# A change to a kernel

A Trainium2 kernel in raw Bass. Each change is traced through the code before it is run; then its result is given, and at the end why.

## The inputs

From the reference program:

~~~python
D_MODEL = 2048
BATCH = 1
SEQ = 256
DEPTH = 2
HEAD_DIM = 128
GRID_W = 64
BLOCK = 128
EPS = 1e-6
A_HEADS = 8
NA_ROWS = 8
NA_COLS = 16
B_Q_HEADS = 8
B_KV_HEADS = 2
AXIAL_THETA = 10000.0
C_Q_HEADS = 12
C_KV_HEADS = 4
C_WINDOW = 128
C_SIDE_BLOCKS = -(-C_WINDOW // BLOCK)
D_DILATIONS = ((128, 1), (512, 4), (2048, 16))
D_GROUPS = len(D_DILATIONS)
D_SLOTS = 4
D_Q_HEADS = D_GROUPS * D_SLOTS
ROPE_THETA = 500000.0
ROPE_DIMS = HEAD_DIM // 4
FFN_HIDDEN = ((-(-8 * D_MODEL // 3)) + 255) // 256 * 256
N_EVEN = (DEPTH + 1) // 2
N_ODD = DEPTH // 2
AB_IN = (3 * A_HEADS + B_Q_HEADS + 2 * B_KV_HEADS) * HEAD_DIM
AB_OUT = (A_HEADS + B_Q_HEADS) * HEAD_DIM
CD_IN = (C_Q_HEADS + 2 * C_KV_HEADS + D_Q_HEADS + 2 * D_SLOTS) * HEAD_DIM
CD_OUT = (C_Q_HEADS + D_SLOTS) * HEAD_DIM
kernel_name = "hybrid_natten_axial_window_dilated_encoder"
_drawn_inputs = setup_inputs
def setup_inputs(seed: int = 0) -> dict:
    key = jax.random.key(seed)
    ks = jax.random.split(key, 20)
    nrm = lambda k, shape, sc: jax.random.normal(k, shape, jnp.float32) * sc
    gain = lambda k, shape: 1.0 + 0.05 * jax.random.normal(k, shape, jnp.float32)
    return {
        "x": nrm(ks[0], (BATCH, SEQ, D_MODEL), 1.0),
        "attn_norm": gain(ks[1], (DEPTH, D_MODEL)),
        "ffn_norm": gain(ks[2], (DEPTH, D_MODEL)),
        "ab_w_in": nrm(ks[3], (N_EVEN, D_MODEL, AB_IN), D_MODEL ** -0.5),
        "ab_w_out": nrm(ks[4], (N_EVEN, AB_OUT, D_MODEL), AB_OUT ** -0.5),
        "a_q_norm": gain(ks[5], (N_EVEN, HEAD_DIM)),
        "a_k_norm": gain(ks[6], (N_EVEN, HEAD_DIM)),
        "a_rpb": nrm(ks[7], (N_EVEN, A_HEADS, 2 * NA_ROWS - 1, 2 * NA_COLS - 1), 0.5),
        "b_q_norm": gain(ks[8], (N_EVEN, HEAD_DIM)),
        "b_k_norm": gain(ks[9], (N_EVEN, HEAD_DIM)),
        "cd_w_in": nrm(ks[10], (N_ODD, D_MODEL, CD_IN), D_MODEL ** -0.5),
        "cd_w_out": nrm(ks[11], (N_ODD, CD_OUT, D_MODEL), CD_OUT ** -0.5),
        "c_q_norm": gain(ks[12], (N_ODD, HEAD_DIM)),
        "c_k_norm": gain(ks[13], (N_ODD, HEAD_DIM)),
        "c_sink": nrm(ks[14], (N_ODD, C_Q_HEADS), 0.5),
        "d_q_norm": gain(ks[15], (N_ODD, HEAD_DIM)),
        "d_k_norm": gain(ks[16], (N_ODD, HEAD_DIM)),
        "w_gate": nrm(ks[17], (DEPTH, D_MODEL, FFN_HIDDEN), D_MODEL ** -0.5),
        "w_up": nrm(ks[18], (DEPTH, D_MODEL, FFN_HIDDEN), D_MODEL ** -0.5),
        "w_down": nrm(ks[19], (DEPTH, FFN_HIDDEN, D_MODEL), FFN_HIDDEN ** -0.5),
    }
def setup_inputs(seed=0):
    import zlib
    import numpy as np
    out = dict(_drawn_inputs(seed))
    spreads = {}
    factors = {'attn_norm': 2.739,
     'a_q_norm': 5.45,
     'a_k_norm': 6.192,
     'b_q_norm': 8.0,
     'b_k_norm': 8.0,
     'c_q_norm': 8.0,
     'c_k_norm': 8.0,
     'c_sink': 8.0,
     'd_q_norm': 8.0,
     'd_k_norm': 8.0}
    for name, (base, spread) in spreads.items():
        noise = np.random.default_rng([zlib.crc32(name.encode()), seed]).standard_normal(out[name].shape)
        drawn = base * np.exp(spread * noise) if base else spread * noise
        out[name] = __import__('jax').numpy.asarray(drawn.astype(out[name].dtype))
    for name, factor in factors.items():
        out[name] = (out[name] * factor).astype(out[name].dtype)
    return out
~~~

## The kernel

This version passes the check below. Parts that the changes do not touch are left out, as marked.

~~~python
from contextlib import ExitStack
import concourse.bass as bass
from concourse import mybir
F32 = mybir.dt.float32
F32R = mybir.dt.float32r
BF16 = mybir.dt.bfloat16
ALU = mybir.AluOpType
ACT = mybir.ActivationFunctionType
AX = mybir.AxisListType
P = 128
SEQ = 256
TOK = SEQ // P
D_MODEL = 2048
FFN = 5632
DH = 128
N = 512
KC = D_MODEL // P
HC = FFN // P
XT = D_MODEL // N
HT = FFN // N
# ... lines 21 to 23 left out
RING = 4
LEAD = RING - 1
UC = 2
KU = KC // UC
assert KU % RING == 0
PAIRS = HC // 2
SEVEN = (((6, 9, 12, 15, 18), (5, 8, 11, 14)), ((6, 9, 12, 15, 18), (3, 6, 9, 12, 15, 18)))
SEVENS = [[(d, p) for d in range(2) for p in SEVEN[layer][d]] for layer in range(2)]
# ... lines 32 to 36 left out
TU = 2 * PAIRS
TWIN_END = [[[max(i for i, (tile, _) in enumerate(units) if tile == j) for j in range(2)] for units in twins]
            for twins in TWIN_UNITS]
SEVEN_END = [[2 * sevens[-1] + 1 for sevens in twins] for twins in SEVEN]
# ... lines 41 to 59 stand in the diff
COMBINE_AT = 2 * UP_SEVEN[-1] + 1 + RING
assert UP_TILES % 2 == 0
AB_TILES = [(8, "kv_b", 0), (6, "q_b", 0), (7, "q_b", 4), (0, "q_a", 0), (2, "k_a", 0), (4, "v_a", 0),
# ... lines 63 to 76 left out
OUT_UNITS = [(n, k) for half in range(2) for n in range(2) for k in range(4 * half, 4 * half + 4)]
# ... lines 78 to 143 left out
    for layer, (tiles, items, chunks) in enumerate(((AB_TILES, AB_ITEMS, AB_CHUNKS), (CD_TILES, CD_ITEMS, CD_CHUNKS))):
# ... lines 145 to 161 left out
        self.eng, self.sem, self.n = eng, sem, 0
# ... lines 163 to 166 left out
def encoder(nc, x, attn_gain, ffn_gain, ab_w_in, ab_w_out, a_gain, a_bias, b_gain, cd_w_in, cd_w_out,
            cd_gain, cd_gain_rot, sink, w_gate, w_up, w_down, ident, ident16, masks, axial, partial, out):
    ph, mixers, n_units = plan()
    with ExitStack() as ctx:
        def sb(name, shape, dt=F32, c=ctx):
            return c.enter_context(nc.sbuf_tensor(name, shape, dt))
        def sem(name):
            return ctx.enter_context(nc.semaphore(name))
# ... lines 175 to 202 left out
        with ExitStack() as norm:
            xt_hi = sb("xt_hi", [P, KC, SEQ], F32R, c=norm)
            xt_lo = sb("xt_lo", [P, KC, SEQ], F32R, c=norm)
# ... lines 206 to 209 left out
        a_raw = sb("a_raw", [P, UC, SEQ])
        s_hi = sb("s_hi", [P, 4, P], F32R)
        s_lo = sb("s_lo", [P, 4, P], F32R)
        w_raw = sb("w_raw", [P, RING, UC, N])
        w_hi = sb("w_hi", [P, RING, UC, N], F32R)
        w_lo = sb("w_lo", [P, RING, UC, N], F32R)
        stages = sb("stages", [P, 4, TOK, N])
        stage = [stages[:, k] for k in range(4)]
        with ExitStack() as down:
            rows_hi_sb = sb("rows_hi_sb", [P, 4, P], F32R, c=down)
            rows_lo_sb = sb("rows_lo_sb", [P, 4, P], F32R, c=down)
        probs = sb("probs", [P, 3, TOK, SEQ])
        turn_sb = sb("turn_sb", [P, 4, SEQ])
        with ExitStack() as mix:
# ... lines 224 to 226 left out
            with ExitStack() as cd:
                mask_c = sb("mask_c", [P, TOK, SEQ], BF16, c=cd)
# ... lines 229 to 236 stand in the diff
            kt_b = sb("kt_b", [P, 1, 4, TOK, 2, 32], c=ab)
            v_b = sb("v_b", [P, TOK, 2 * DH], c=ab)
# ... lines 239 to 260 left out
        ht_hi = sb("ht_hi", [P, HC, SEQ], F32R)
        ht_lo = sb("ht_lo", [P, HC, SEQ], F32R)
# ... lines 263 to 277 left out
        hi_ready = sem("hi_ready")
        lo_ready = sem("lo_ready")
# ... lines 280 to 316 left out
        stored = sem("stored")
        s_summed = sem("s_summed")
# ... lines 319 to 325 stand in the diff
        p1_copied = sem("p1_copied")
        combined = sem("combined")
# ... lines 328 to 332 left out
        extra_ready = sem("extra_ready")
        t2_summed = sem("t2_summed")
# ... lines 335 to 348 stand in the diff
        def only_bank(odd, which):
            return psum[:, (4 if odd else 0) + which, :]
        def plain_bank(d, j, tok):
            return bank_of(d == 0, j, tok)
# ... lines 353 to 365 stand in the diff
            return i + (layer * (UP_TILES + XT // 2) - UP_FIRST)
        def down_combination(layer, d):
            return (layer + 1) * UP_TILES + layer * XT // 2 + d
        def down_move(n):
            return mixers[0].move0 + len(mixers[0].qk_tiles) + 2 + HT + n
        def up_move(layer, i):
            return i + (mixers[layer].move0 + len(mixers[layer].qk_tiles) + 2)
        def up_unit(layer, i, idx):
            return i * UPU + (ph["up", layer]["u"] + idx)
        def turned_chunk(c):
            return turn_sb[:].rearrange("p a (t c i) -> p t a c i", t=TOK, c=4)[:, :, :, c, :]
        def twin_unit(layer, d, i):
            return ph["down", layer]["u"] + TU * d + i
# ... lines 379 to 455 left out
        def _(sp):
            def load(u, slot, src, c0, n, cols, first=False):
                if not first:
                    sp.wait_ge(lo_ready, u - RING + 1)
                rows = src[c0 * P:(c0 + n) * P, cols].rearrange("(c p) n -> p c n", p=P)
                sp.dma_start(w_raw[:, slot, 0:n, :], rows).then_inc(w_loaded[slot], 16)
            def load_first(cols):
                for c, loaded in enumerate((half_loaded, w_loaded[0])):
                    sp.dma_start(w_raw[:, 0, c, :], ab_w_in[c * P:c * P + P, cols]).then_inc(loaded, 16)
# ... lines 465 to 520 left out
            def move_probs(v):
                m = mixers[0]
                for n in range(AB_MOVED):
                    slot, use = n % 2, n // 2
                    if v == m.write_tick(n):
                        sp.wait_ge(probs_turned, n + 1)
                        if use:
                            sp.wait_ge(probs_landed[slot], 64 * use)
                        sp.dma_start(probs_dram[slot].rearrange("p b x -> p (b x)"),
                                     turned_probs(slot)).then_inc(probs_out[slot], 16)
                    if v == m.write_tick(n) + 2:
                        sp.wait_ge(probs_out[slot], 16 * (use + 1))
# ... lines 533 to 535 left out
                        for b in range(4):
                            rows = probs_dram[slot, :, b].rearrange("(a j) x -> j a x", a=4)
                            sp.dma_start(dst[32 * b:32 * b + 32], rows).then_inc(probs_landed[slot], 16)
# ... lines 539 to 618 left out
        def _(pe):
            def unit(u, slot, hi, lo, chunks, pair, use, first, last, other_banks=False):
                if isinstance(u, int) and u == 0:
                    for c, chunk in enumerate(chunks):
                        pe.wait_ge(*((half_lo, 1) if c == 0 else (lo_ready, 1)))
# ... lines 624 to 631 left out
                pe.wait_ge(lo_ready, u + 1)
# ... lines 633 to 655 left out
            def attention(layer, t):
                m = mixers[layer]
                for n, (kind, h, _, at, _) in enumerate(m.items):
                    if t == at:
# ... lines 660 to 662 left out
                        slot = 0 if kind == "d" else n % 3
# ... lines 664 to 721 left out
            for layer in range(2):
# ... lines 723 to 754 left out
                def seven_products(odd, u, slot, rows, p, sums, lows, s, rows_done, first, last):
                    a, b = slot, (slot + 1) % RING
                    t_hi_of, t_lo_of = sums[1], sums[2]
                    s_hi_of, s_lo_of = lows
                    pe.wait_ge(lo_ready, u + 1)
                    own(only_bank(odd, 0), rows, p, 0, 0, w_hi[:, a, 0, :], w_lo[:, a, 0, :], first, last)
                    mm = own(bank_of(odd, 0, 0), rows, p, 1, 0, w_hi[:, a, 1, :], w_lo[:, a, 1, :], False)
                    mm.then_inc(unit_used, 1)
                    pe.wait_ge(lo_ready, u + 2)
                    pe.wait_ge(s_ready, rows_done)
                    mm = three(bank_of(odd, 1, 0), s_hi_of[:, 3, :], s_lo_of[:, 3, :], w_hi[:, b, 1, :], w_lo[:, b, 1, :],
                               False)
                    mm.then_inc(unit_used, 1)
                    pe.wait_ge(tl_ready, s * 2 + 4)
                    for k, t, which in ((0, 0, 1), (2, 1, 3), (1, 2, 2)):
                        three(only_bank(odd, which), s_hi_of[:, k, :], s_lo_of[:, k, :], t_hi_of[:, t, :], t_lo_of[:, t, :],
                              first, last)
                    own(bank_of(odd, 0, 1), rows, p, 1, 1, t_hi_of[:, 3, :], t_lo_of[:, 3, :],
                        False).then_inc(seven_used, 1)
                def up_tile(i, odd, twin, first=False):
                    for idx, (j, p) in enumerate(UP_UNITS):
# ... lines 776 to 778 left out
                        elif idx == 0:
                            pe.wait_ge(acc_free[0], i * TOK + TOK * (pu["a"] - 1))
                            pe.wait_ge(acc_free[1], i * TOK + TOK * (pu["b"] - 1))
# ... lines 782 to 795 stand in the diff
                            for c in range(UC):
                                mm = own(bank_of(odd, j, tok), (xt_hi, xt_lo), p, c, tok, w_hi[:, idx % RING, c, :],
                                         w_lo[:, idx % RING, c, :], p == 0 and c == 0, idx == UP_END[j] and c == UC - 1)
# ... lines 799 to 808 left out
                def plain_unit(d, i, j, p):
                    if p == 0 and j == 0 and d:
                        pe.wait_ge(combined, down_combination(layer, d) + 1)
                    pe.wait_ge(lo_ready, twin_unit(layer, d, i) + 1)
                    for tok in range(TOK):
                        for c in range(UC):
                            mm = own(plain_bank(d, j, tok), (ht_hi, ht_lo), p, c, tok, w_hi[:, i % RING, c, :], w_lo[:, i % RING, c, :],
# ... lines 816 to 838 left out
        def _(act):
            def split(u, slot, n=UC, ring_full=True):
                act.wait_ge(w_loaded[slot], loads(u, slot))
                if ring_full:
                    act.wait_ge(unit_used, u - RING + 1)
                nc.scalar.activation(w_hi[:, slot, 0:n, :], w_raw[:, slot, 0:n, :], ACT.Copy).then_inc(hi_ready, 1)
# ... lines 845 to 870 left out
            def residual_hi(layer, name, n):
# ... lines 872 to 876 left out
                for half in range(2):
                    for c in range(2 * half, 2 * half + 2):
                        if moved(name, n):
                            dst = xt_hi[:, n * 4 + c, :].rearrange("p (t a i) -> p t a i", t=TOK, a=4)
                            src = residual_chunk(name, c)
                        else:
                            dst, src = chunk_of(xt_hi, n * 4, c), turn_sb[:, c, :]
                        ins = nc.scalar.activation(dst, src, ACT.Copy, scale=gain_of(gain, n * 4, c))
                    ins.then_inc(t_hi, 1)
            def store(n):
                dst = out.rearrange("(t p) n -> p t n", p=P)
                for tok in range(TOK):
                    act.wait_ge(added, TOK * n + tok + 1)
                    act.dma_start(dst[:, tok, n * N:n * N + N], stage[n % 2][:, tok, :]).then_inc(stored, 16)
            def split_lower(u, slot):
# ... lines 892 to 901 stand in the diff
                if s is not None:
                    act.wait_ge(seven_used, s + 1)
                act.wait_ge(s_summed, r + 1)
                nc.scalar.activation(high, raw, ACT.Copy).then_inc(s_hi_ready, 1)
            def twin_tiles(layer):
                for d in range(XT // 2):
                    for i, (j, p) in enumerate(TWIN_UNITS[layer][d]):
                        u = twin_unit(layer, d, i)
                        seven = p in SEVEN[layer][d]
                        if seven and j == 1:
                            split_lower(u, i % RING)
                        else:
                            split(u, i % RING)
                        if d == 0:
                            finish_last(layer, i)
                        if layer == 0:
                            if TU * d + i in SSQ_AT:
                                residual_ssq(0, "down", SSQ_AT.index(TU * d + i))
                            if TU * d + i + 1 in PARTS_AT[:2]:
                                residual_hi(0, "down", PARTS_AT.index(TU * d + i + 1))
# ... lines 922 to 928 stand in the diff
                                act.wait_ge(x_combined, 2 * layer + d)
                            nc.scalar.activation(stage[2][:, 0, :], seven_bank(d, 0), ACT.Copy).then_inc(p1_copied, 1)
# ... lines 931 to 937 left out
            def silu(layer, i, odd, twin):
                pu = ph["up", layer]
                if twin:
                    act.wait_ge(acc_free[0], i * 2 + (2 * pu["a"] + 2))
                elif i:
                    act.wait_ge(blocks_ready, up_move(layer, i - 1) + 1)
                for tok in range(TOK):
                    if not twin:
                        tok_done(0, tok, i + (pu["a"] + 1), up_unit(layer, i, UP_END[0] + 1))
                    src = stage[2][:, tok, :] if twin else bank_of(odd, 0, tok)
# ... lines 948 to 952 left out
            def hidden_hi(layer, i):
                act.wait_ge(landed, up_move(layer, i) * 64 + 64)
                for c in range(4):
                    dst = ht_hi[:, bass.ds(i * 4 + c, 1), :].rearrange("p c t -> p (c t)")
# ... lines 957 to 959 left out
            def finish_up(layer, i, odd, twin, idx, kind):
                if idx == (SILU_AT if twin else 1):
                    if isinstance(i, int) and i == 0:
                        act.wait_ge(rstd_ready, 2 * layer + 2)
                        act.wait_ge(x_stored, RES["down", layer] + 1)
                    silu(layer, i, odd, twin)
                if idx == kind[3] - 1:
                    hidden_hi(layer, i)
            def finish_last(layer, idx):
                finish_up(layer, HT - 1, False, True, idx, TENTH)
                if UPU + idx == NINTH[3] - 1:
                    hidden_hi(layer, HT - 2)
# ... lines 972 to 978 stand in the diff
                    if before is None:
                        if idx == LEAD + 2:
# ... lines 981 to 995 stand in the diff
                        nc.scalar.activation(stage[2][:, 0, :], only_bank(odd, 0), ACT.Copy).then_inc(p1_copied, 1)
            def evacuate(layer, p):
# ... lines 998 to 1002 left out
                raw = stage[m.raw_stage(p)] if kind[0] in "qk" else None
                if kind[0] in "qk" and m.qk_rank[p] > 1:
                    act.wait_ge(blocks_ready, m.move0 + m.qk_rank[p] - 1)
                for tok in range(TOK):
# ... lines 1007 to 1009 left out
                    if kind == "kv_b":
                        nc.scalar.activation(v_b[:, tok, :], acc[:, 2 * DH:], ACT.Copy)
                        nc.scalar.activation(raw[:, tok, 0:2 * DH], acc[:, 0:2 * DH], ACT.Copy).then_inc(acc_free[0], 1)
                    elif kind[0] == "v":
                        dst = {"v_a": v_a, "v_c": v_c, "v_d": v_d}[kind][:, tok, h0 * DH:h0 * DH + N]
                        nc.scalar.activation(dst, acc, ACT.Copy, scale=scale).then_inc(acc_free[0], 1)
                    else:
                        nc.scalar.activation(raw[:, tok, :], acc, ACT.Copy, scale=scale).then_inc(acc_free[0], 1)
            def scale_first():
# ... lines 1019 to 1021 left out
                raw = stage[mixers[0].raw_stage(0)]
# ... lines 1023 to 1118 left out
            for layer in range(2):
                m, pi, po, pu, pd = mixers[layer], *(ph[s, layer] for s in ("in", "out", "up", "down"))
                for p in range(len(m.tiles)):
                    for k in range(KU):
# ... lines 1123 to 1127 left out
                        if u == 0:
                            act.wait_ge(half_loaded, 16)
                            nc.scalar.activation(w_hi[:, 0, 0, :], w_raw[:, 0, 0, :], ACT.Copy).then_inc(half_hi, 1)
                            input_hi(1)
                            act.wait_ge(w_loaded[0], 16)
                            nc.scalar.activation(w_hi[:, 0, 1, :], w_raw[:, 0, 1, :], ACT.Copy).then_inc(hi_ready, 1)
# ... lines 1134 to 1157 left out
                for i in range(len(OUT_UNITS)):
                    if i == LEAD:
                        evacuate(layer, len(m.tiles) - 1)
                    split(po["u"] + i, i % RING)
# ... lines 1162 to 1169 left out
                up_tile(layer, 1, True, True, FIRST)
                up_tile(layer, 2, False, True, TWIN)
                with act.Fori(0, (UP_LAST - 4) // 2) as j:
                    up_tile(layer, j * 2 + 3, True, True, TWIN, TWIN)
                    up_tile(layer, j * 2 + 4, False, True, TWIN, TWIN)
                up_tile(layer, UP_LAST - 1, True, True, TWIN, TWIN)
                up_tile(layer, UP_LAST, False, True, NINTH, TWIN)
                twin_tiles(layer)
            act.wait_ge(stored, 16 * TOK * (XT + 1))
        @block.vector
# ... lines 1180 to 1189 stand in the diff
                else:
                    dve.wait_ge(unit_used, units)
            def fill_to_xt(hi_count, bank, chunk, gain, gain_col):
                dve.wait_ge(t_hi, hi_count)
                for c in range(2):
                    hi = xt_hi[:, bass.ds(chunk + c, 1), :].rearrange("p c t -> p (c t)")
                    lo = xt_lo[:, bass.ds(chunk + c, 1), :].rearrange("p c t -> p (c t)")
                    ins = nc.vector.scalar_tensor_tensor(out=lo, in0=t_bank(bank)[:, c, :],
                                                         scalar=gain_x[:, gain, bass.ds(gain_col + c, 1)],
                                                         in1=hi.bitcast(F32), op0=ALU.mult, op1=ALU.subtract)
# ... lines 1200 to 1229 left out
            def residual_lo(layer, name, n):
# ... lines 1231 to 1235 left out
                for half in range(2):
                    dve.wait_ge(t_hi, n * 2 + (ph[name, layer]["th"] + half + 1))
# ... lines 1238 to 1312 left out
            def up_combine(layer, i, odd):
                c = up_combination(layer, i)
                dve.wait_ge(seven_used, up_sum(layer, i, UP_QUADS - 1) + 2)
                dve.wait_ge(blocks_ready, up_move(layer, i - 1) + 1)
                dve.wait_ge(p1_copied, c + 1)
                nc.vector.tensor_tensor(up_total, only_bank(odd, 2), stage[2][:, 0, :], ALU.add).then_inc(total_ready, 1)
                dve.wait_ge(total_ready, up_rank(layer, i) + 1)
                nc.vector.tensor_tensor(stage[3][:, 0, :], only_bank(odd, 1), up_total, ALU.add)
                nc.vector.tensor_tensor(stage[2][:, 1, :], only_bank(odd, 3), up_total, ALU.add).then_inc(extra_ready, 1)
# ... lines 1322 to 1376 left out
            def query_tile_work(layer, q, p, after):
                m = mixers[layer]
                kind = m.tiles[p][1]
                raw, spare = stage[m.raw_stage(p)], stage[2]
# ... lines 1381 to 1402 left out
            def key_tile_work(layer, q, p, after):
# ... lines 1404 to 1406 left out
                raw, spare = stage[m.raw_stage(p)], stage[2]
# ... lines 1408 to 1428 left out
            def attention(layer, t):
                m = mixers[layer]
                for n in m.pv:
                    kind, h, _, _, at = m.items[n]
                    if t == at + 1:
# ... lines 1434 to 1436 left out
                        nc.vector.tensor_tensor(by_parity(ht_lo[:, c, :], kind), o_view(kind),
                                                by_parity(ht_hi[:, c, :].bitcast(F32), kind),
                                                ALU.subtract).then_inc(ot_ready, 1)
# ... lines 1440 to 1444 left out
                for n, (kind, h, at, *_) in enumerate(m.items):
# ... lines 1446 to 1496 left out
                    if t == m.exp_tick(n) + 1:
# ... lines 1498 to 1508 left out
                        slot = 0 if kind == "d" else n % 3
# ... lines 1510 to 1527 left out
            def row_sums(r, p, rows, a_of, s_of):
                pair = slice(UC * p, UC * p + UC)
                if r:
                    dve.wait_ge(s_ready, r)
                step.then(nc.vector.tensor_tensor(a_of, rows[0][:, pair, :].bitcast(F32), rows[1][:, pair, :].bitcast(F32),
                                                  ALU.add))
                a11, a12, a21, a22 = (a_of[:, c, tok * P:tok * P + P] for tok in range(TOK) for c in range(UC))
                nc.vector.tensor_tensor(s_of[:, 2, :], a21, a11, ALU.subtract)
                step.then(nc.vector.tensor_tensor(s_of[:, 0, :], a21, a22, ALU.add))
                step.then(nc.vector.tensor_tensor(s_of[:, 1, :], s_of[:, 0, :], a11, ALU.subtract))
                nc.vector.tensor_tensor(s_of[:, 3, :], a12, s_of[:, 1, :], ALU.subtract).then_inc(s_summed, 1)
            def row_lows(r, raw, high, low):
                dve.wait_ge(s_hi_ready, r + 1)
                nc.vector.tensor_tensor(low, raw, high.bitcast(F32), ALU.subtract).then_inc(s_ready, 1)
            def loads(u, slot):
                if isinstance(u, int):
# ... lines 1544 to 1562 stand in the diff
                    dve.wait_ge(th_ready, s * 2 + (half + 1))
                    two = slice(2 * half, 2 * half + 2)
                    nc.vector.tensor_tensor(low[:, two, :], raw[:, two, :], high[:, two, :].bitcast(F32),
                                            ALU.subtract).then_inc(tl_ready, 1)
            def split_lower(u, b):
                dve.wait_ge(hi_ready, u + 1)
                nc.vector.tensor_tensor(w_lo[:, b, 1, :], w_raw[:, b, 1, :], w_hi[:, b, 1, :].bitcast(F32),
                                        ALU.subtract).then_inc(lo_ready, 1)
            def up_tile(layer, i, odd, twin, before, earlier=None):
                for idx, (j, p) in enumerate(UP_UNITS):
                    u = up_unit(layer, i, idx)
                    if before is None and idx == LEAD - 1:
                        residual_add(layer, "out", XT - 1)
                    if before:
# ... lines 1577 to 1585 stand in the diff
                        if LEAD - 1 <= idx < LEAD + 3:
                            turn(layer, "out", XT - 1, idx - LEAD + 1)
# ... lines 1588 to 1603 stand in the diff
                def cols(j):
                    return slice((2 * d + j) * N, (2 * d + j) * N + N)
                dve.wait_ge(seven_used, down_sum(layer, d, SEVEN[layer][d][-1]) + 2)
# ... lines 1607 to 1619 left out
            def output_add(n):
# ... lines 1621 to 1624 left out
                for tok in range(TOK):
                    tok_done(0, tok, ph["down", 1]["a"] + n + 1, twin_unit(1, d, TWIN_END[1][d][j]) + 1)
                    nc.vector.tensor_tensor(stage[j][:, tok, :], plain_bank(d, j, tok), x_res[:, tok, n * N:n * N + N],
                                            ALU.add).then_inc(added, 1)
            def twin_tiles(layer):
                sums, rows_raw, rows_of = DOWN_T[layer], DOWN_S_RAW[layer], DOWN_S[layer]
                for d in range(XT // 2):
                    for i, (j, p) in enumerate(TWIN_UNITS[layer][d]):
                        at = TU * d + i
                        if d == 0:
                            finish_last(layer, i)
                        if layer == 1 and d == 1 and i == LEAD - 1:
                            output_add(1)
# ... lines 1638 to 1646 stand in the diff
                            if 0 <= at - ADD_AT[2] < 4:
                                turn(0, "down", 2, at - ADD_AT[2])
# ... lines 1649 to 1663 stand in the diff
                        output_add(2 * d)
                if layer == 1:
                    output_add(XT - 1)
            for layer in range(2):
                m, pi, po, pu, pd = mixers[layer], *(ph[s, layer] for s in ("in", "out", "up", "down"))
                for p in range(len(m.tiles)):
                    for k in range(KU):
# ... lines 1671 to 1674 left out
                        if layer == 0 and p == 0 and k == 0:
                            dve.wait_ge(half_hi, 1)
                            nc.vector.tensor_tensor(w_lo[:, 0, 0, :], w_raw[:, 0, 0, :], w_hi[:, 0, 0, :].bitcast(F32),
                                                    ALU.subtract).then_inc(half_lo, 1)
                            input_lo(1)
                            dve.wait_ge(hi_ready, 1)
                            nc.vector.tensor_tensor(w_lo[:, 0, 1, :], w_raw[:, 0, 1, :], w_hi[:, 0, 1, :].bitcast(F32),
                                                    ALU.subtract).then_inc(lo_ready, 1)
# ... lines 1683 to 1732 left out
        def _(pool):
# ... lines 1734 to 1757 left out
            def keep_residual(layer, name):
                if name == "out":
                    for n in range(XT):
                        wait_residual(pool, layer, name, n)
                        nc.gpsimd.tensor_copy(x_res[:, :, n * N:n * N + N], stage[0][:]).then_inc(x_stored, 1)
                    return
                with pool.Fori(0, XT) as n:
                    wait_residual(pool, layer, name, n)
                    nc.gpsimd.tensor_copy(x_res[:, :, bass.ds(n * N, N)], stage[0][:]).then_inc(x_stored, 1)
# ... lines 1767 to 1775 left out
def rope_tables(pos, dims, theta):
    import numpy as np
    half = dims // 2
# ... lines 1779 to 1843 left out
~~~

## The check

Each version is built for the chip and then run in the instruction-level simulator with its race detector on. The run must end, and the outputs must be finite and agree with the reference within bounds. A version can fail by a data race, a semaphore race, a deadlock, NaN or inf, wrong values, a read of memory that it has not written, or a refusal by the build. The simulator fills memory that was never written with NaN and refuses most reads of bytes that still belong to an earlier tile.

## Change 1, to the kernel above

~~~diff
--- before.py
+++ after.py
@@ -41,19 +41,22 @@
 assert TU % RING == 0 and all(SEVEN_END[layer][d] < TWIN_END[layer][d][0] for layer in range(2) for d in range(2))
 ADD_AT = (TU - 1, TU + LEAD - 1, TU + TWIN_END[0][1][0] + LEAD)
 SSQ_AT = tuple(at + 3 for at in ADD_AT)
-BLOCKS_AT, OUT_AT, BACK_AT, PARTS_AT = (TU - 1, TU + 13), (TU + 5, TU + 18), (TU + 10, TU + 23), (TU + 12, TU + 26, 2 * TU - 1)
+BLOCKS_AT, OUT_AT, BACK_AT, PARTS_AT = (TU - 1, TU + 16), (TU + 6, TU + 24), (TU + 12, TU + 30), (TU + 15, TU + 33, 2 * TU - 1)
 UP_PAIRS = KU
 UP_PLAIN_END = 6
 UP_UNITS = [(j, p) for p in range(UP_PLAIN_END) for j in range(2)]
 UP_UNITS += [(j, p) for j in range(2) for p in range(UP_PLAIN_END, UP_PAIRS)]
 UPU = len(UP_UNITS)
 UP_END = [max(i for i, (tile, _) in enumerate(UP_UNITS) if tile == j) for j in range(2)]
-UP_SEVEN = (2, 5)
+UP_SEVEN = (1, 3, 5)
+UP_FIRST_SEVEN = UP_SEVEN[1:]
+UP_ROWS = UP_FIRST_SEVEN + UP_SEVEN[:1]
 UP_QUADS = len(UP_SEVEN)
 UP_FIRST, UP_LAST = 1, HT - 1
 UP_TILES = UP_LAST - UP_FIRST + 1
+UP_SUMS = UP_TILES * UP_QUADS + len(UP_FIRST_SEVEN) - UP_QUADS
 GATE_AT, SILU_AT, UP_AT = 1, 3, 4
-FIRST, TWIN = (3, 11, 14, 15), (12, UPU + 1, UPU + 6, UPU + 9)
+FIRST, TWIN = (3, 11, 14, 15), (12, UPU + 1, UPU + 4, UPU + 8)
 NINTH, TENTH = (12, UPU + 1, UPU + 4, UPU + 6), (8, 14, 20, 22)
 UP_KINDS = [FIRST] + [TWIN] * (UP_TILES - 2) + [NINTH, TENTH]
 assert len(UP_KINDS) == HT
@@ -229,8 +232,8 @@
                 mask_d = sb("mask_d", [P, TOK, 2, SEQ], BF16, c=cd)
         with ExitStack() as down:
             sums_raw = sb("sums_raw", [P, 4, N], c=down)
-        up_s_hi = sb("up_s_hi", [P, UP_QUADS, 4, P], F32R)
-        up_s_lo = sb("up_s_lo", [P, UP_QUADS, 4, P], F32R)
+        up_s_hi = sb("up_s_hi", [P, 2, 4, P], F32R)
+        up_s_lo = sb("up_s_lo", [P, 2, 4, P], F32R)
         with ExitStack() as ab:
             sb("ab_pad0", [P, KC, SEQ], c=ab)
             qt_b = sb("qt_b", [P, 2, TOK, 4, P], c=ab)
@@ -319,7 +322,6 @@
         s_hi_ready = sem("s_hi_ready")
         s_ready = sem("s_ready")
         t13_summed = sem("t13_summed")
-        t24_summed = sem("t24_summed")
         th_ready = sem("th_ready")
         tl_ready = sem("tl_ready")
         seven_used = sem("seven_used")
@@ -335,14 +337,13 @@
         up_t_raw = stages[:, 0:2].rearrange("p a t n -> p (a t) n")
         up_t_hi = ht_hi[:, HC - 8:HC, :].rearrange("p c t -> p (c t)").rearrange("p (k n) -> p k n", k=4)
         up_t_lo = ht_lo[:, HC - 8:HC, :].rearrange("p c t -> p (c t)").rearrange("p (k n) -> p k n", k=4)
-        up_a_raw = probs[:, 0]
-        up_s_raw = probs[:, 1].rearrange("p t k -> p (t k)").rearrange("p (k n) -> p k n", k=4)
         up_total = probs[:, 2].rearrange("p t k -> p (t k)")
         UP_T = (up_t_raw, up_t_hi, up_t_lo)
         half_xt = [t[:, KC // 2:, :].rearrange("p c t -> p (c t)").rearrange("p (k n) -> p k n", k=4) for t in (xt_hi, xt_lo)]
         DOWN_T = ((sums_raw[:], *half_xt), (t_raw[:], t_hi_sb[:], t_lo_sb[:]))
         DOWN_A = (stage[1][:, 0, :].rearrange("p (c t) -> p c t", c=UC), a_raw[:])
         DOWN_S_RAW = (stage[1][:, 1, :].rearrange("p (k n) -> p k n", k=4), s_raw[:])
+        UP_S = [(up_s_hi[:, 0], up_s_lo[:, 0]), (up_s_hi[:, 1], up_s_lo[:, 1]), (rows_hi_sb[:], rows_lo_sb[:])]
         DOWN_S = ((rows_hi_sb, rows_lo_sb), (s_hi, s_lo))
         def bank_of(odd, j, tok):
             return psum[:, (0 if odd else 4) + 2 * j + tok, :]
@@ -353,13 +354,15 @@
         def seven_bank(d, which):
             return only_bank(d == 0, which)
         def down_sum(layer, d, p):
-            return (layer + 1) * UP_TILES * UP_QUADS + layer * len(SEVENS[0]) + SEVENS[layer].index((d, p))
+            return (layer + 1) * UP_SUMS + layer * len(SEVENS[0]) + SEVENS[layer].index((d, p))
         def up_rows(layer, q):
             return layer * (UP_QUADS + len(SEVENS[0])) + q
         def down_rows(layer, d, p):
             return up_rows(layer, UP_QUADS) + SEVENS[layer].index((d, p))
         def up_sum(layer, i, q):
-            return i * UP_QUADS + (layer * (UP_TILES * UP_QUADS + len(SEVENS[0])) - UP_FIRST * UP_QUADS + q)
+            return i * UP_QUADS + (layer * (UP_SUMS + len(SEVENS[0])) + UP_SUMS - HT * UP_QUADS + q)
+        def up_sevens(i):
+            return UP_FIRST_SEVEN if isinstance(i, int) and i == UP_FIRST else UP_SEVEN
         def up_rank(layer, i):
             return i + (layer * UP_TILES - UP_FIRST)
         def up_combination(layer, i):
@@ -782,14 +785,14 @@
                             if twin or isinstance(i, int):
                                 done = up_combination(layer, i) if twin else up_combination(layer, UP_LAST + 1)
                                 pe.wait_ge(combined, done + 1)
-                        if twin and p in UP_SEVEN:
+                        if twin and p in up_sevens(i):
                             if j == 0:
-                                q = UP_SEVEN.index(p)
-                                if q == 0:
+                                q, first_seven = UP_SEVEN.index(p), p == up_sevens(i)[0]
+                                if first_seven:
                                     pe.wait_ge(acc_free[0], i * TOK + TOK * pu["a"])
                                     pe.wait_ge(acc_free[1], i * TOK + TOK * pu["b"])
-                                seven_products(odd, u, idx % RING, (xt_hi, xt_lo), p, UP_T, (up_s_hi[:, q], up_s_lo[:, q]),
-                                               up_sum(layer, i, q), up_rows(layer, UP_QUADS), q == 0, q == UP_QUADS - 1)
+                                seven_products(odd, u, idx % RING, (xt_hi, xt_lo), p, UP_T, UP_S[UP_ROWS.index(p)],
+                                               up_sum(layer, i, q), up_rows(layer, UP_QUADS), first_seven, q == UP_QUADS - 1)
                             continue
                         pe.wait_ge(lo_ready, u + 1)
                         for tok in range(TOK):
@@ -892,10 +895,10 @@
                 act.wait_ge(w_loaded[slot], loads(u, slot))
                 act.wait_ge(unit_used, u - RING + 1)
                 nc.scalar.activation(w_hi[:, slot, 1, :], w_raw[:, slot, 1, :], ACT.Copy).then_inc(hi_ready, 1)
-            def sums_hi(s, half, sums):
+            def sums_hi(u, s, half, sums):
                 raw, high, _ = sums
                 act.wait_ge(seven_used, s + 1)
-                act.wait_ge(t13_summed if half == 0 else t24_summed, s + 1)
+                act.wait_ge(*((t13_summed, s + 1) if half == 0 else (lo_ready, u + 1)))
                 two = slice(2 * half, 2 * half + 2)
                 nc.scalar.activation(high[:, two, :], raw[:, two, :], ACT.Copy).then_inc(th_ready, 1)
             def rows_hi(r, high, raw, s):
@@ -922,7 +925,7 @@
                         if seven and j == 0:
                             rows_hi(down_rows(layer, d, p), DOWN_S[layer][0][:], DOWN_S_RAW[layer], down_sum(layer, d, p))
                             for half in range(2):
-                                sums_hi(down_sum(layer, d, p), half, DOWN_T[layer])
+                                sums_hi(u, down_sum(layer, d, p), half, DOWN_T[layer])
                         if i == SEVEN_END[layer][d] + LEAD:
                             act.wait_ge(seven_used, down_sum(layer, d, SEVEN[layer][d][-1]) + 2)
                             if d:
@@ -972,7 +975,7 @@
             def up_tile(layer, i, odd, twin, before, earlier=None):
                 for idx, (j, p) in enumerate(UP_UNITS):
                     u = up_unit(layer, i, idx)
-                    if twin and p in UP_SEVEN and j == 1:
+                    if twin and p in up_sevens(i) and j == 1:
                         split_lower(u, idx % RING)
                     else:
                         split(u, idx % RING)
@@ -981,15 +984,16 @@
                             residual_ssq(layer, "out", XT - 1)
                         if idx == LEAD + 3:
                             residual_hi(layer, "out", XT - 1)
-                        if idx in (10, 12):
-                            rows_hi(up_rows(layer, (idx - 10) // 2), up_s_hi[:, (idx - 10) // 2], up_s_raw, None)
+                        if idx in (10, 12, 14):
+                            r = (idx - 10) // 2
+                            rows_hi(up_rows(layer, r), UP_S[r][0], DOWN_S_RAW[0], None)
                     else:
                         finish_up(layer, i - 1, not odd, before != FIRST, idx, before)
                     if earlier and UPU + idx == earlier[3] - 1:
                         hidden_hi(layer, i - 2)
-                    if twin and p in UP_SEVEN and j == 0:
+                    if twin and p in up_sevens(i) and j == 0:
                         for half in range(2):
-                            sums_hi(up_sum(layer, i, UP_SEVEN.index(p)), half, UP_T)
+                            sums_hi(u, up_sum(layer, i, UP_SEVEN.index(p)), half, UP_T)
                     if twin and idx == COMBINE_AT:
                         act.wait_ge(seven_used, up_sum(layer, i, UP_QUADS - 1) + 2)
                         act.wait_ge(blocks_ready, up_move(layer, i - 1) + 1)
@@ -1180,10 +1184,13 @@
         def _(dve):
             step = Steps(dve, dve_step)
             nc.vector.memset(stage[3][:, 0, :], 0.0).then_inc(warm_ready, 1)
-            def split(u, slot, n=UC):
+            def split_seven(u, slot):
                 dve.wait_ge(hi_ready, u + 1)
-                nc.vector.tensor_tensor(w_lo[:, slot, 0:n, :], w_raw[:, slot, 0:n, :],
-                                        w_hi[:, slot, 0:n, :].bitcast(F32), ALU.subtract).then_inc(lo_ready, 1)
+                nc.vector.tensor_tensor(w_lo[:, slot], w_raw[:, slot], w_hi[:, slot].bitcast(F32), ALU.subtract)
+            def split(u, slot):
+                dve.wait_ge(hi_ready, u + 1)
+                nc.vector.tensor_tensor(w_lo[:, slot], w_raw[:, slot], w_hi[:, slot].bitcast(F32),
+                                        ALU.subtract).then_inc(lo_ready, 1)
             def tok_done(pair, tok, uses, units):
                 if tok == 0:
                     dve.wait_ge(acc_done[pair], uses)
@@ -1544,19 +1551,19 @@
                     return 16 * (u // RING + 1)
                 return u * (16 // RING) + 16 - (16 // RING) * slot
             def weight_sums(u, a, s, sums):
-                b = (a + 1) % RING
+                b = a + 1
                 raw = sums[0]
                 dve.wait_ge(w_loaded[a], loads(u, a))
                 dve.wait_ge(w_loaded[b], loads(u + 1, b))
                 dve.wait_ge(tl_ready, s * 2 + 2)
                 b12, b22 = w_raw[:, b, 0, :], w_raw[:, b, 1, :]
-                nc.vector.tensor_tensor(raw[:, 0, :], b12, w_raw[:, a, 0, :], ALU.subtract)
-                nc.vector.tensor_tensor(raw[:, 1, :], b12, b22, ALU.subtract).then_inc(t13_summed, 1)
+                b11_b22 = w_raw[:].rearrange("p r c n -> p (r c) n")[:, UC * a:UC * a + 4:3, :]
+                nc.vector.tensor_tensor(raw[:, 0:2, :], b12.unsqueeze(1).broadcast_to([P, 2, N]), b11_b22,
+                                        ALU.subtract).then_inc(t13_summed, 1)
                 dve.wait_ge(t13_summed, s + 1)
                 nc.vector.tensor_tensor(raw[:, 2, :], b22, raw[:, 0, :], ALU.subtract).then_inc(t2_summed, 1)
                 dve.wait_ge(t2_summed, s + 1)
-                nc.vector.tensor_tensor(raw[:, 3, :], w_raw[:, a, 1, :], raw[:, 2, :], ALU.subtract).then_inc(t24_summed, 1)
-                dve.wait_ge(t24_summed, s + 1)
+                nc.vector.tensor_tensor(raw[:, 3, :], w_raw[:, a, 1, :], raw[:, 2, :], ALU.subtract).then_inc(lo_ready, 1)
             def sum_lows(s, sums):
                 raw, high, low = sums
                 for half in range(2):
@@ -1577,9 +1584,11 @@
                         finish_up(layer, i - 1, not odd, before != FIRST, idx, before)
                     if earlier and UPU + idx == earlier[3]:
                         hidden_lo(layer, i - 2)
-                    if twin and p in UP_SEVEN and j == 1:
+                    if twin and p in up_sevens(i) and j == 1:
                         sum_lows(up_sum(layer, i, UP_SEVEN.index(p)), UP_T)
                         split_lower(u, idx % RING)
+                    elif twin and p in up_sevens(i):
+                        split_seven(u, idx % RING)
                     else:
                         split(u, idx % RING)
                     if before is None:
@@ -1588,16 +1597,16 @@
                         if idx == LEAD + 3:
                             residual_lo(layer, "out", XT - 1)
                             mean_square(2 * layer + 1)
-                        if idx in (10, 12):
+                        if idx in (10, 12, 14):
                             r = (idx - 10) // 2
-                            row_lows(up_rows(layer, r), up_s_raw, up_s_hi[:, r], up_s_lo[:, r])
-                        if idx in (8, 10):
+                            row_lows(up_rows(layer, r), DOWN_S_RAW[0], *UP_S[r])
+                        if idx in (8, 10, 12):
                             r = (idx - 8) // 2
-                            row_sums(up_rows(layer, r), UP_SEVEN[r], (xt_hi, xt_lo), up_a_raw, up_s_raw)
-                    if twin and j == 1 and p + 1 in UP_SEVEN:
+                            row_sums(up_rows(layer, r), UP_ROWS[r], (xt_hi, xt_lo), DOWN_A[0], DOWN_S_RAW[0])
+                    if twin and j == 0 and p in up_sevens(i):
                         if isinstance(i, int) and i == UP_FIRST:
                             dve.wait_ge(x_stored, RES["down", layer] + 1)
-                        weight_sums(u + 1, (idx + 1) % RING, up_sum(layer, i, UP_SEVEN.index(p + 1)), UP_T)
+                        weight_sums(u, idx % RING, up_sum(layer, i, UP_SEVEN.index(p)), UP_T)
                     if twin and idx == COMBINE_AT:
                         up_combine(layer, i, odd)
             def combine(layer, d):
@@ -1638,9 +1647,11 @@
                         if layer == 0 and at in ADD_AT:
                             residual_add(0, "down", ADD_AT.index(at))
                         u = twin_unit(layer, d, i)
-                        seven, next_seven = p in SEVEN[layer][d], p + 1 in SEVEN[layer][d]
-                        if not seven or j == 0:
+                        seven = p in SEVEN[layer][d]
+                        if not seven:
                             split(u, i % RING)
+                        elif j == 0:
+                            split_seven(u, i % RING)
                         if layer == 0:
                             if at in BLOCKS_AT:
                                 residual_blocks(0, "down", BLOCKS_AT.index(at))
@@ -1649,15 +1660,13 @@
                             if at in PARTS_AT:
                                 residual_lo(0, "down", PARTS_AT.index(at))
                         if seven and j == 0:
+                            weight_sums(u, i % RING, down_sum(layer, d, p), sums)
                             row_lows(down_rows(layer, d, p), rows_raw, rows_of[0][:], rows_of[1][:])
                             sum_lows(down_sum(layer, d, p), sums)
                         if seven and j == 1:
                             split_lower(u, i % RING)
-                        if next_seven:
-                            if j == 0:
-                                row_sums(down_rows(layer, d, p + 1), p + 1, (ht_hi, ht_lo), DOWN_A[layer], rows_raw)
-                            else:
-                                weight_sums(u + 1, (i + 1) % RING, down_sum(layer, d, p + 1), sums)
+                        if p + 1 in SEVEN[layer][d] and j == 0:
+                            row_sums(down_rows(layer, d, p + 1), p + 1, (ht_hi, ht_lo), DOWN_A[layer], rows_raw)
                         if i == SEVEN_END[layer][d] + LEAD:
                             combine(layer, d)
                     if layer == 1:
~~~

### Trace

1. The diff, in order.
- Constants: the residual tick lists move. `UP_SEVEN` becomes (1, 3, 5), with `UP_FIRST_SEVEN` (3, 5) and `UP_ROWS` (3, 5, 1). `UP_SUMS` is new, and `TWIN` becomes (12, UPU+1, UPU+4, UPU+8).
- `up_s_hi/lo`: the 2 is now literal, so the size is unchanged. `t24_summed` is removed.
- `up_a_raw/up_s_raw` (in `probs`) go, replaced by `DOWN_A[0]`/`DOWN_S_RAW[0]` in `stage[1]`. `UP_S[2]` is `rows_hi_sb/rows_lo_sb`.
- `down_sum` and `up_sum` are renumbered, and `up_sevens` is new.
- PE: `first_seven` and operands from `UP_S`.
- ACT: `sums_hi` waits on `lo_ready` for half 1, and a third `rows_hi` is added.
- DVE: `split_seven` has no increment. `weight_sums` moves into unit u, merges two subtractions and increments `lo_ready`. A third row sum is added.

2. Numbering. HT=11 and UP_TILES=10, so `UP_SUMS` = 30+2-3 = 29. `up_sum(0,1,1)` = 3+29-33+1 = 0, (1,2) gives 1, (2,0) gives 2 and (10,2) gives 28. `down_sum(0)` starts at 29 and has 9 entries, to 37. `up_sum(1,1,1)` = 3+38-4+1 = 38, the last is 66, and `down_sum(1)` starts at 58+9 = 67. The sequence is contiguous, so every `s+1`, `s*2+2` and `seven_used` count stays aligned. For a Fori index, `up_sevens` returns all three, which matches tiles 3 to 8 on ACT and DVE and 3 to 10 on PE.

3. Row order. Layer 0 makes r=0,1,2 for p=3,5,1, and `UP_S[UP_ROWS.index(p)]` picks the same buffers. PE waits `s_ready` ≥ `up_rows(layer, 3)`: 3, then 12+3 = 15 after nine down rows. This agrees with the increments.

4. The merged subtraction. Up sevens sit at idx 2, 6, 10, so a=2 and b=3. The slice 4:8:3 gives rows 4 and 7, which are b11 and b22. Down sevens have idx 2p (as `SEVEN_END` = 2p+1 says), so a is 0 or 2; a=0 gives rows 0 and 3. `b = a + 1` never leaves the ring. raw[0]=b12-b11 and raw[1]=b12-b22, as before. Both inputs are SBUF starting at partition 0, and the zero-step broadcast is a read. This is legal.

5. Does `lo_ready` cover `w_lo` when `split_seven` does not increment? The final subtraction on the same engine does: `raw[:, 3, :] ... then_inc(lo_ready, 1)`. The Trainium skill's VectorE page says the next op does not start until the pipe empties, but warns that this is no visibility fence for a same-engine read after write. Here DVE does not read that `w_lo`; PE does. Between the two ops lie a merged subtraction with a wait on `t13_summed` and another with a wait on `t2_summed`, so the earlier write is well past. The last read of `w_raw[a]` is the incrementing instruction itself, so SP's reload wait (`lo_ready, u - RING + 1`) still covers it. Slot b is released by `split_lower`, which is later.

6. Removed `t24_summed` waits. ACT half 1 waits `lo_ready` u+1, whose increment is raw[3], and raw[3] itself waited for raw[2] through `t2_summed`. DVE's `sum_lows` reads raw only after `th_ready`, hence after ACT saw those writes. The DVE self-wait is therefore covered. Unit counts on `lo_ready` remain one per unit: j==0 from `weight_sums`, j==1 from `split_lower`.

7. Can unit u block? DVE at u waits for load u+1. SP issues that once `lo_ready` ≥ u-2, which is satisfied by units before u. The old placement at u-1 needed the same load earlier, so this is looser. In down, ACT does split, rows_hi, sums_hi; DVE does split_seven, weight_sums, row_lows, sum_lows. Each DVE wait follows its ACT producer and the reverse. No cycle.

8. PE now wants the other PSUM half at idx 2 instead of 4: `wait_ge(acc_free[1], ...)`. With `UP_AT = 4`, the previous twin tile's up half is presumably freed by DVE at idx 4. Can DVE get there while PE stands at idx 2? DVE idx 2 and 3 need ACT's hi at idx 2 and 3, which need `unit_used` only up to idx -1. `sums_hi` needs the previous seven, which is done. SILU at 3 comes after ACT's `split_lower`. At idx 4 DVE runs `finish_up` before `split`, so it needs nothing from PE idx 2. The load at idx 4 needs only DVE idx 0. Suspicion closed, the acc_free lines themselves being left out. In tile 1 the first seven is idx 6, after FIRST's early work at 3.

9. PSUM starts. p=0 at idx 0 and 1 starts all four `bank_of` banks before p=1 adds with `False`. The `only_bank` banks start with `first_seven` and end at q==2. In tile 1 the start is p=3, where q=1, and the flag is no longer tied to q==0. Correct.

10. `rows_hi_sb/lo` lie in a stack closed before `probs`, so they take probs[:,0] and probs[:,1], 2 KiB each. `up_total` is probs[:,2]: disjoint. The old `up_a_raw` and `up_s_raw` in those bytes are gone, so no row sum tramples them. Layer 0 down overwrites them only after `act.wait_ge(seven_used, s + 1)` with s=29, i.e. after the up sums. ACT's first write at idx 14 follows `s_summed` from DVE, later than the point where DVE formerly wrote probs. Whether another omitted helper uses probs[:,0:2] during up tiles is not visible.

11. `stage[1]` as row scratch in tile 0. ACT ssq is at idx 5, and DVE at idx 8 follows ACT's later `hi_ready`. Pool copies `stage[0]` only. `row_sums` r+1 follows `row_lows` r at idx 10 and 12. The last ACT read is at idx 14, acknowledged by `s_hi_ready`. Tile 1's `weight_sums` then writes stage[0:2] after `x_stored`. Ordered.

12. Ticks. Blocks 1 at TU+16 follows PARTS 0 at TU+15; OUT 24 > 16; BACK 30 > 24; PARTS 1 at 33. The third turn begins at TU+`TWIN_END`+3. With sevens to idx 29 and seven more j=0 units, that end is at least 36, so turn is at TU+39 or later. ACT's half at PARTS-1 follows BACK: 14 > 12 and 32 > 30. TWIN: move back at 4, hi at 7, lo at 8, and the next blocks at 12. NINTH already used UPU+4.

13. Could blocks at TU+16 clash with row data held in stage[1] from idx 14 to 16? The old OUT at TU+18 would also have overlapped the row sums at 14 had blocks lived there, so they do not.

14. Weighing. No fault was found. The riskiest access is PE's read of `w_lo` written by the increment-free `split_seven`; it is closed by `then_inc(lo_ready, 1)` on raw[3]. The residue is unseen uses of probs[:,0:2] or stage[1], and the acc_free point at idx 4. The forecast is a pass.

Verdict before the run: it passes the check (chance of passing: 82 in 100).

### Result

The version passed the check.

## Why change 1 passed

A near version failed with a data race:

~~~text
RaceCondition: Single-core race (core 0)
WRITE(w_raw) without proper synchronization with prior op READ(w_raw) which is DVE instruction #407, but this WRITE is only synchronized with DVE instructions through #406. The current op is SDMA packets on HWDGE queue of SP (qSPDynamicHW) engines 0,1,2,3,4,5,6,7,8,9,10,11,12,13,14,15 (#253 on engine 0).
Prior Instruction I-14428 : DVE TensorTensor wait:S[tl_ready]>=2 out=[dt.float32@stages_set:[[4096, 128], [1, 1024]]] in=[dt.float32@w_raw_set+3072:[[4096, 128], [0, 2], [1, 512]], dt.float32@w_raw_set+2048:[[4096, 128], [1536, 2], [1, 512]]] op=AluOpType.subtract  update:S[t13_summed]++1
[cut]
~~~

From that version to this one (the hunks that bear on the fault; 4 others are left out):

~~~diff
--- before.py
+++ after.py
@@ -1186,8 +1185,11 @@
             step = Steps(dve, dve_step)
             nc.vector.memset(stage[3][:, 0, :], 0.0).then_inc(warm_ready, 1)
-            def split(u, slot, n=UC):
+            def split_seven(u, slot):
                 dve.wait_ge(hi_ready, u + 1)
-                nc.vector.tensor_tensor(w_lo[:, slot, 0:n, :], w_raw[:, slot, 0:n, :],
-                                        w_hi[:, slot, 0:n, :].bitcast(F32), ALU.subtract).then_inc(lo_ready, 1)
+                nc.vector.tensor_tensor(w_lo[:, slot], w_raw[:, slot], w_hi[:, slot].bitcast(F32), ALU.subtract)
+            def split(u, slot):
+                dve.wait_ge(hi_ready, u + 1)
+                nc.vector.tensor_tensor(w_lo[:, slot], w_raw[:, slot], w_hi[:, slot].bitcast(F32),
+                                        ALU.subtract).then_inc(lo_ready, 1)
             def tok_done(pair, tok, uses, units):
                 if tok == 0:
@@ -1562,6 +1564,5 @@
                 nc.vector.tensor_tensor(raw[:, 2, :], b22, raw[:, 0, :], ALU.subtract).then_inc(t2_summed, 1)
                 dve.wait_ge(t2_summed, s + 1)
-                nc.vector.tensor_tensor(raw[:, 3, :], w_raw[:, a, 1, :], raw[:, 2, :], ALU.subtract).then_inc(t24_summed, 1)
-                dve.wait_ge(t24_summed, s + 1)
+                nc.vector.tensor_tensor(raw[:, 3, :], w_raw[:, a, 1, :], raw[:, 2, :], ALU.subtract).then_inc(lo_ready, 1)
             def sum_lows(s, sums):
                 raw, high, low = sums
@@ -1587,4 +1588,6 @@
                         sum_lows(up_sum(layer, i, UP_SEVEN.index(p)), UP_T)
                         split_lower(u, idx % RING)
+                    elif twin and p in up_sevens(i):
+                        split_seven(u, idx % RING)
                     else:
                         split(u, idx % RING)
@@ -1646,6 +1649,8 @@
                         u = twin_unit(layer, d, i)
                         seven = p in SEVEN[layer][d]
-                        if not seven or j == 0:
+                        if not seven:
                             split(u, i % RING)
+                        elif j == 0:
+                            split_seven(u, i % RING)
                         if layer == 0:
                             if at in BLOCKS_AT:
~~~

The delicate place is the reload of ring slot a while the seven-product sums still read its raw weights. `weight_sums` now runs in unit u itself, after that unit's split, and reads `w_raw[:, a, ...]` for the merged subtraction and for raw[3]. SP reuses the slot after `sp.wait_ge(lo_ready, u - RING + 1)`, so the increment of `lo_ready` for a seven unit has to come after the last of those reads. It does: `split_seven` carries no increment, and the raw[3] subtraction, the last reader of slot a, ends in `.then_inc(lo_ready, 1)`.

In the near version `split` still incremented `lo_ready` at j == 0 before `weight_sums` ran. The message shows the result: an SP DMA writing `w_raw` is ordered only through DVE #406, while DVE #407, I-14428, the merged subtraction that updates `t13_summed`, still reads it. #406 is likely that split.

Before the change, `weight_sums(u + 1, ...)` ran in the preceding unit, ahead of unit u+1's split and its increment, so the same wait covered the reads.

The deciding rule is the message's: a write must be synchronized with the prior read. The wait and the increment that meet it are in the code.

The trace in hindsight. Step 5 decided it: "The last read of `w_raw[a]` is the incrementing instruction itself, so SP's reload wait ... still covers it" is what the near version lacked. Step 14 ranks PE's read of `w_lo` as riskiest, while the near version failed on `w_raw`; the same increment closes both. Step 6's count, one `lo_ready` per unit, agrees with the code.

Step 8 says "presumably" and rests on left-out accumulator lines; step 10 leaves other uses of probs open; step 12 rests on left-out residual helpers; step 13 infers from the old ticks where blocks live. The pass settles these doubts for the simulator; on a chip they are not run.

To carry over. When reads of a ring slot move after the operation that used to release it, check that the semaphore the reloading DMA waits on proves the last read of that slot complete, for example because the last reader of that slot or a later compute instruction on the same engine increments it, and that each unit still increments it exactly once.
